# Hybrid layer step with stick-breaking attention and a state-space branch

A Trainium2 kernel in Tile, and a series of changes to it. Each change is traced through the code, then its result is given.

The kernel projects 1024 prompt and 32 sample tokens through 24 weight chunks, with every operand split into a high and a low part for three-term TensorE products. `pipeline()` walks the attention units (pair p, head h, block j): `s1_unit` makes the weights with sigmoids and a product scan, and `s3_unit` transposes them and queues their value matmuls in `pvq`, which `push_pv` and `w_tiles` empty in order. `weave` interleaves these units with fill work by the cost of each yield; the fills are the remaining projections, then `ssm_half`, which stores the state-space part of the output in `yp_d`. The last block multiplies `att_d` by its half of w_out, adds `yp_d`, normalizes and stores `y_out` in nine row blocks. Tracked dependences place all semaphores, and each pool tag hands its slots out in the order of first writes.

## The inputs

The reference program's inputs, by name, type and shape:

~~~text
x_prompt: float32 [1, 1024, 1024]
x_sample: float32 [1, 32, 1024]
cache_k: float32 [1, 1, 1024, 8, 64]
cache_v: float32 [1, 1, 1024, 8, 64]
state_ssm_re: float32 [1, 1, 32, 64]
state_ssm_im: float32 [1, 1, 32, 64]
ln_g: float32 [1, 1024]
w_in: float32 [1, 1024, 3072]
ssm_a_re: float32 [1, 32, 64]
ssm_a_im: float32 [1, 32, 64]
ssm_log_dt: float32 [1, 32]
ssm_b_re: float32 [1, 32, 64, 16]
ssm_b_im: float32 [1, 32, 64, 16]
ssm_c_re: float32 [1, 32, 16, 64]
ssm_c_im: float32 [1, 32, 16, 64]
ssm_d: float32 [1, 512]
w_glu: float32 [1, 512, 512]
b_glu: float32 [1, 512]
g_att: float32 [1, 512]
g_ssm: float32 [1, 512]
w_out: float32 [1, 1024, 1024]
final_g: float32 [1024]
~~~

## The kernel

This version passes the check below. Parts that the changes do not touch are left out, as marked.

~~~python
import math
from contextlib import ExitStack
import concourse.bass as bass
import concourse.tile as tile
from concourse import mybir
from concourse._compat import with_exitstack
F32 = mybir.dt.float32
F32R = mybir.dt.float32r
BF = mybir.dt.bfloat16
I32 = mybir.dt.int32
AF = mybir.ActivationFunctionType
OP = mybir.AluOpType
D = 1024
TP = 1024
TS = 32
T = TP + TS
H = 8
KT = D // 128
EPS = 1e-6
TC = [(0, 256), (256, 384), (640, 416)]
NM = 416
NCH = 133
NB = 134
NK = 25
RSA = (1, 11, 13)
RSW = (14, 6, 6)
RSS = (9, 13, 17)
PST = 34
TMB = 1
WDVE = 1
PAY = 0
WAIT = {"W": 2, "U": 8, "b": 2, "S": 2, "glu": (14, 8, 8), "T": 2, "y": 14}
MAGIC = 12582912.0
TURN = 6.2831845
NEG = -1e30
CW = 1057
RATIO = (1.4, 1.4, 1.4, 1.4, 1.4, 1.4, 1.4, 1.4)
VIRT = 0.0
LAG = 2
DY = 1500.0
WY = 500.0
DEC = [(2, 0, 3), (3, 0, 3)]
@with_exitstack
def hymba_step(ctx, tc, xT, xn, w_in, ln_g, kcT, vc, w_glu, b_glu, w_out, g_att, g_ssm, final_g,
               prm, h0, bmat, cvec, cbd, dsk, consts_in,
               y_out, kT_out, vT_out, st_out):
    nc = tc.nc
    const = ctx.enter_context(tc.tile_pool(name="const", bufs=1))
    big = ctx.enter_context(tc.tile_pool(name="big", bufs=1))
    wst = ctx.enter_context(tc.tile_pool(name="wst", bufs=2))
    dram = ctx.enter_context(tc.tile_pool(name="dram", bufs=1, space=bass.MemoryType.DRAM))
    psum = ctx.enter_context(tc.tile_pool(name="psum", bufs=1, space=bass.MemoryType.PSUM))
    ctx.enter_context(tc.manual_schedule())
    def pt(tag, n):
        return psum.tile([128, 512], F32, name=tag, tag=tag, bufs=n)
    def p_pj():
        return pt("pj", 2)
    def p_z():
        return pt("z", 2)
    def p_tr():
        return pt("tr", 2)
    def p_pv():
        return pt("pv", 2)
    def act(out, in_, f=AF.Copy, **kw):
        nc.scalar.activation(out, in_, f, **kw)
    def tt(out, a, b, op, eng=None):
        (eng or nc.vector).tensor_tensor(out, a, b, op)
# ... lines 68 to 72 left out
    lng = const.tile([128, KT], F32, name="lng")
    nc.sync.dma_start(lng, ln_g)
    xh = big.tile([128, KT, T], F32R, name="xh")
    xl = big.tile([128, KT, T], F32R, name="xl")
    raw_t, hi_t, lo_t = {}, {}, {}
    NWC = 24
    def w_load(ci):
        r = wst.tile([128, KT // 2, 128], F32, name="w_raw")
        nc.scalar.dma_start(r, w_in[ci // 2][:, KT // 2 * (ci % 2):KT // 2 * (ci % 2 + 1)])
        raw_t[ci] = r
    def w_split(ci, eng=None):
        if ci % 2 == 0:
            hi_t[ci // 2] = wst.tile([128, KT, 128], F32R, name="w_hi")
            lo_t[ci // 2] = wst.tile([128, KT, 128], F32R, name="w_lo")
# ... lines 87 to 91 left out
    V, QK, GA = (10, 11, 16, 20), (8, 13, 17, 21), (12, 15, 19, 23)
    ident = const.tile([128, 128], F32, name="ident")
    identb = const.tile([128, 128], BF, name="identb")
    maskb = const.tile([128, 160], BF, name="maskb")
    ones = const.tile([128, 1], F32, name="ones")
    nc.vector.memset(ones, 1.0)
    mhalf = const.tile([128, 1], F32, name="mhalf")
    nc.vector.memset(mhalf, -0.5)
    gatt = const.tile([128, 4], F32, name="gatt")
    gssm = const.tile([128, 4], F32, name="gssm")
    bglu = const.tile([128, 4], F32, name="bglu")
    rsA = const.tile([128, 9], F32, name="rsA")
    rsS = const.tile([128, 9], F32, name="rsS")
    Q = {}
    def open_pair0():
        p0 = ctx.enter_context(tc.tile_pool(name="p0", bufs=1))
        Q["A"] = p0.tile([128, TP], F32R, name="qA")
        Q["K"] = p0.tile([128, TP], F32R, name="kA")
        qB[0] = p0.tile([128, TP], F32R, name="qB0")
        kB[0] = p0.tile([128, TP], F32R, name="kB0")
        kL[0] = p0.tile([128, TP], F32R, name="kL0")
        vS[0] = p0.tile([128, 8, 256], F32R, name="vS0")
        for nm in ("BDh", "BDl"):
            Q[nm] = p0.tile([128, 4, 128], F32R, name=nm)
            nc.gpsimd.memset(Q[nm].bitcast(F32), 0.0)
        Q["KSh"] = p0.tile([128, 4, TS], F32R, name="KSh")
        Q["KSl"] = p0.tile([128, 4, TS], F32R, name="KSl")
        for nm in ("VSh", "VSl"):
            Q[nm] = p0.tile([TS, 4, 128], F32R, name=nm)
        Q["p"] = p0
        Q["sqA"] = p0.tile([128, T], F32, name="sqA")
    qB, kB, kL, vS = {}, {}, {}, {}
    kvst = ctx.enter_context(tc.tile_pool(name="kvst", bufs=2))
    ssm_d = dram.tile([128, 4, T], F32, name="ssm_d")
    att_d = dram.tile([128, 4, T], F32, name="att_d")
    tga_d = dram.tile([128, 4, TP], F32, name="tga_d")
    yp_d = dram.tile([T, D], F32, name="yp_d")
    def rsqrt(out, src, inv_n, t1, t2):
        g = nc.gpsimd
        ts(t1, src, inv_n, EPS, OP.mult, OP.add, g)
        tt(out, t1, mhalf[:t1.shape[0]].to_broadcast(list(t1.shape)), OP.pow, g)
        tt(t2, out, out, OP.mult, g)
        tt(t2, t2, t1, OP.mult, g)
        ts(t2, t2, -0.5, 1.5, OP.mult, OP.add, g)
        tt(out, out, t2, OP.mult, g)
    def sums(rs, sq):
        pp = p_tr()
        s_, a_, b_ = rsc, rst[:, 0], rst[:, 1]
        nc.vector.memset(s_, 1.0)
        for b in range(9):
            n = min(128, T - 128 * b)
            nc.tensor.matmul(pp[:n, b:b + 1], sq[:, 128 * b:128 * b + n], ones,
                             start=True, stop=True)
        nc.vector.tensor_copy(s_[:, 0:8], pp[:, 0:8])
        nc.vector.tensor_copy(s_[0:TS, 8:9], pp[0:TS, 8:9])
        rsqrt(rs, s_, 1.0 / 512, a_, b_)
    s2 = ExitStack()
    ss = s2.enter_context(tc.tile_pool(name="ss", bufs=1))
    pin = ss.tile([128, 3, 16], F32, name="pin")
    nc.sync.dma_start(pin, prm)
    xTr = xT.rearrange("(k p) t -> p k t", p=128)
    rsx = const.tile([128, T], F32, name="rsx")
    xin = tc.tile_pool(name="xin", bufs=1, side="right")
    xp = xin.__enter__()
    xr = {}
    def x_load(i):
        t0, n = TC[i]
        xr[i] = xp.tile([128, KT, n], F32, name=f"xr{i}")
        for k in range(0, KT, 4):
            nc.sync.dma_start(xr[i][:, k:k + 4], xTr[:, k:k + 4, t0:t0 + n])
    def x_split(i, k):
        t0, n = TC[i]
        c = xh[:, k, t0:t0 + n]
        act(c, xr[i][:, k], scale=lng[:, k:k + 1])
        nc.vector.scalar_tensor_tensor(xl[:, k, t0:t0 + n], xr[i][:, k], lng[:, k:k + 1], c,
                                       OP.mult, OP.subtract)
    def x_sq(i):
        act(xr[i], xr[i], AF.Square)
    rsc = const.tile([128, 9], F32, name="rsc")
    rst = const.tile([128, 2, 9], F32, name="rst")
# ... lines 172 to 202 left out
    w0 = ss.tile([128, KT, 128], F32, name="w0", tag="U", bufs=2)
    for h in range(2):
# ... lines 205 to 207 left out
        if h == 0:
            xr[0] = xp.tile([128, KT, n], F32, name="xr0")
# ... lines 210 to 214 left out
    cst = ss.tile([128, 160], F32, name="cst", tag="V", bufs=2)
# ... lines 216 to 230 left out
    def spawn(g):
        tasks.append([0, g])
# ... lines 233 to 244 left out
    def p_c():
        n_b[0] += 1
        return p_pv() if n_b[0] % 3 == 2 else p_pj()
    def after(f, m):
        if m >= 0:
            yield f"{f}{m}"
    n_b = [0]
    later = []
    def run_later():
        for f in list(later):
            f[0] -= 1
        while later and later[0][0] <= 0:
            later.pop(0)[1]()
    def proj(ci, evac, bank=p_pj):
        wh, wl = hi_t.pop(ci), lo_t.pop(ci)
        for i, (t0, n) in enumerate(TC):
            ps = bank()
            for k in range(KT):
                for a, b, f in ((wh, xh, 0), (wh, xl, 1), (wl, xh, 2)):
                    nc.tensor.matmul(ps[:, :n], a[:, k], b[:, k, t0:t0 + n],
                                     start=(k == 0 and f == 0), stop=(k == KT - 1 and f == 2))
                if i < 2 and k == 4 and ci + 1 < NWC:
                    w_split(2 * ci + 2 + i, nc.vector if ci < WDVE else None)
                if k == 1 and i and 2 * ci + 2 + i < 2 * NWC:
                    w_load(2 * ci + 2 + i)
                yield 3 * (n + 6) / 2.4
                run_later()
            evac(i, t0, n, ps)
        yield 0.0
    def scaled(i, t0, n, ps, st):
        o = st.tile([128, NM], F32, name="kv_out")
        tt(o[:, :n], ps[:, :n], rsx[:, t0:t0 + n], OP.mult)
        return o
    def flush():
        while later:
            run_later()
    def split_q(p, st):
        def evac(i, t0, n, ps):
            m = min(n, TP - t0)
            c = slice(t0, t0 + m)
            qo = scaled(i, t0, n, ps, st)
            qa, qb = Q["A"], qB[p % 2]
            act(qa[0:64, c], qo[0:64, :m])
            act(qb[64:128, c], qo[64:128, :m])
            tt(qa[64:128, c], qo[0:64, :m], qa[0:64, c], OP.subtract)
            tt(qb[0:64, c], qo[64:128, :m], qb[64:128, c], OP.subtract)
            if m < n:
                for hh in range(2):
                    r = slice(64 * hh, 64 * hh + 64)
                    s = 32 * (2 * (p % 2) + hh)
                    act(Q["BDh"][r, p, s:s + 32], qo[r, m:n])
                    tt(Q["BDl"][r, p, s:s + 32], qo[r, m:n], Q["BDh"][r, p, s:s + 32], OP.subtract)
        return evac
    def split_k(p, st):
        def evac(i, t0, n, ps):
            m = min(n, TP - t0)
            c = slice(t0, t0 + m)
            ko = scaled(i, t0, n, ps, st)
            nc.sync.dma_start(kT_out[p * 128:(p + 1) * 128, t0:t0 + n], ko[:, :n])
            ka, kb, kl = Q["K"], kB[p % 2], kL[p % 2]
            act(ka[0:64, c], ko[0:64, :m])
            act(kb[64:128, c], ko[64:128, :m])
            tt(kl[0:64, c], ko[0:64, :m], ka[0:64, c], OP.subtract)
            tt(kl[64:128, c], ko[64:128, :m], kb[64:128, c], OP.subtract)
            act(ka[64:128, c], ko[0:64, :m])
            act(kb[0:64, c], ko[64:128, :m])
            if m < n:
                act(Q["KSh"][:, p], ko[:, m:n])
                tt(Q["KSl"][:, p], ko[:, m:n], Q["KSh"][:, p], OP.subtract)
        return evac
    def split_v(p, st):
        def evac(i, t0, n, ps):
            vo = scaled(i, t0, n, ps, st)
            nc.sync.dma_start(vT_out[p * 128:(p + 1) * 128, t0:t0 + n], vo[:, :n])
            def fin():
                m = min(n, TP - t0)
                nb = m // 128
                pp = p_tr()
                for b in range(nb):
                    nc.tensor.transpose(pp[:, b * 128:(b + 1) * 128], vo[:, b * 128:(b + 1) * 128], ident)
                if m < n:
                    nc.tensor.transpose(pp[0:TS, nb * 128:(nb + 1) * 128], vo[:, m:n], ident)
                b0 = t0 // 128
                stack_v(vS[p % 2][:, b0:b0 + nb], pp[:, :nb * 128].rearrange("p (b c) -> p b c", b=nb))
                if m < n:
                    e = pp[0:TS, nb * 128:(nb + 1) * 128]
                    act(Q["VSh"][:, p], e)
                    tt(Q["VSl"][:, p], e, Q["VSh"][:, p], OP.subtract)
            later.append([5, fin])
        return evac
# ... lines 335 to 340 left out
    def drain(g):
        for _ in g:
            pass
    def wout_gen():
        for k in range(KT):
            for c in (slice(0, 512), slice(512, 1024)):
                r = wst.tile([128, 512], F32, name="w_raw")
                nc.scalar.dma_start(r, w_out[:, k, c])
                yield 900.0
                act(xh[:, k, c], r)
                tt(xl[:, k, c], r, xh[:, k, c], OP.subtract, nc.gpsimd)
                yield 900.0
    with ExitStack() as s1:
        Y1 = {}
        def open_y1():
# ... lines 356 to 358 left out
            y1 = s1.enter_context(tc.tile_pool(name="y1", bufs=1, side="right"))
            Y1["y"] = y1.tile([128, 4, T], F32, name="y_nat")
            Y1["g"] = y1.tile([128, 4, T], F32, name="tgs")
        h0t = ss.tile([128, 2, 16], F32, name="h0t")
        nc.sync.dma_start(h0t, h0)
        bm = ss.tile([128, 2, 16, 16], F32, name="bm", tag="Y")
        nc.sync.dma_start(bm, bmat)
        dst = ss.tile([128, 32], F32, name="dst")
        nc.sync.dma_start(dst, dsk)
        kidx = ss.tile([128, NK], F32, name="kidx")
        nc.sync.dma_start(kidx, consts_in[:, 288:288 + NK])
        P = ss.tile([128, 24, 16], F32, name="P")
        n_p = [0]
        def pv():
            n_p[0] += 1
            return P[:, n_p[0] - 1]
        gp = nc.gpsimd
        def stt(out, a, sc, b_, o1, o2):
            nc.vector.scalar_tensor_tensor(out, a, sc, b_, o1, o2)
        def exp_(out, x, t1, t2):
# ... lines 379 to 400 left out
            ki = ss.tile([128, 16], I32, name="ki")
# ... lines 402 to 404 left out
        hpi = ss.tile([128, 1], F32, name="hpi")
        nc.vector.memset(hpi, math.pi / 2)
        def sincos(s_out, c_out, u, t1):
            act(s_out, u, AF.Sin, scale=TURN)
            stt(t1, u, -1.0, u, OP.mult, OP.min)
            act(c_out, t1, AF.Sin, scale=TURN, bias=hpi)
# ... lines 411 to 418 left out
        def cm(*a):
            for _ in cms(*a):
                pass
        PW = ss.tile([128, 2, 16, 9], F32, name="PW")
        bb = ss.tile([128, 2, 16, 16], F32, name="bb")
        fin = ss.tile([128, 4, 16], F32, name="fin")
        m8, ph, pl, p8 = pv(), pv(), pv(), pv()
        PWn = ss.tile([128, 16, 9], F32, name="PWn")
# ... lines 427 to 478 left out
        def params_c():
            t9 = ss.tile([128, 16, 8], F32, name="t9", tag="Ms")
# ... lines 481 to 486 left out
        def params_d():
# ... lines 488 to 498 left out
            tb = ss.tile([128, 16, 16], F32, name="tb", tag="tW")
# ... lines 500 to 504 left out
        M = {m: {} for m in range(4)}
        RT = ss.tile([128, 2, 16, NK], F32, name="RT")
        def angles():
            u = ss.tile([128, 16, NK], F32, name="ang_u", tag="bst")
            v = ss.tile([128, 16, NK], F32, name="ang_v", tag="W")
# ... lines 510 to 532 left out
        def s_tables(m):
# ... lines 534 to 537 left out
            cb = ss.tile([128, 2, 4, 32], F32, name="cb")
            nc.sync.dma_start(cb, cbd[:, :, g])
            cv = ss.tile([128, 2, 4, 16], F32, name="cv")
# ... lines 541 to 543 left out
            tv = ss.tile([128, 4, 8, 16], F32, name="tV")
            sh = [128, 4, 8, 16]
            yield "pd"
            W = ss.tile([128, 2, 4, 8, 16], F32, name="W")
            t = ss.tile([128, 4, 8, 16], F32, name="tW")
# ... lines 549 to 559 left out
            rot = z["rot"] = ss.tile([128, 2, 4, NB], F32, name="rot", bufs=2)
# ... lines 561 to 567 left out
            dec = z["dec"] = ss.tile([128, 4, NB], F32, name="dec", bufs=2)
# ... lines 569 to 573 left out
            V = z["V"] = ss.tile([128, 2, 4, 8, 16], F32, name="V", bufs=2)
# ... lines 575 to 581 left out
        def s_mats(m):
# ... lines 583 to 587 left out
            WT = ss.tile([128, 2, 4, 128], F32, name="WT")
# ... lines 589 to 602 left out
            Ms = ss.tile([128, 16, 8], F32, name="Ms")
            act(Ms, pm[:, :128].rearrange("p (g c) -> p c g", c=16))
            yield 1
            dd = ss.tile([128, 16, 8], F32, name="dd")
# ... lines 607 to 610 left out
            md = dram.tile([128, 128], F32, name="md", bufs=2)
# ... lines 612 to 615 left out
            Tm = ss.tile([128, 8, 128], F32, name="Tm", bufs=TMB)
# ... lines 617 to 622 left out
        def u_evac(m):
            uj = ss.tile([128, 8, NCH], F32, name="uj", bufs=2)
            nc.gpsimd.memset(uj[:, :, 128:129], 0.0)
            def evac(i, t0, n, ps):
# ... lines 627 to 631 left out
                if i == 2:
                    ud = dram.tile([8, 128, NCH], F32, name="ud", bufs=4)
# ... lines 634 to 637 left out
        UD = {}
        def u_load(m):
# ... lines 640 to 642 left out
            U = ss.tile([128, 8, NCH], F32, name="U", bufs=2)
# ... lines 644 to 646 left out
        def s_states(m):
# ... lines 648 to 654 left out
            b = ss.tile([128, 2, 4, NB], F32, name="bst")
# ... lines 656 to 665 left out
            E = ss.tile([128, 2, 4, NB], F32, name="E")
            t = ss.tile([128, 4, NB], F32, name="st_t")
# ... lines 668 to 688 left out
        def s_out(m):
# ... lines 690 to 696 left out
            Y = ss.tile([128, 8, NCH], F32, name="Y")
# ... lines 698 to 713 left out
            yd = dram.tile([128, 8, NCH], F32, name="yd", bufs=2)
            nc.sync.dma_start(yd, Y)
            yj = ss.tile([128, 8, NCH], F32, name="yj", tag="uj", bufs=2)
# ... lines 717 to 730 left out
        def at_step(slot, k, f, *a):
            ev.setdefault((slot, k), []).append((f, a))
# ... lines 733 to 754 left out
        def open_glu():
# ... lines 756 to 759 left out
            gl = s1.enter_context(tc.tile_pool(name="gl", bufs=1, side="right"))
            G["p"] = gl
            Y1["sq"] = gl.tile([128, T], F32, name="sqS")
            G["h"] = gl.tile([128, 4, 512], F32R, name="wgh")
            G["l"] = gl.tile([128, 4, 512], F32R, name="wgl")
            ra = gl.tile([128, 3, 512], F32, name="wgra", tag="yh")
            rb = gl.tile([128, 1, 512], F32, name="wgrb", tag="yl")
# ... lines 767 to 776 left out
            def g(i, *a):
                yield f"rs{i}"
                f(i, *a)
            return lambda *a: spawn(g(*a))
        G = {}
        YH = {}
        def glu_y(i):
            t0, n = TC[i]
            gl = G["p"]
            yh = gl.tile([128, 4, NM], F32R, name="yh")
            yl = gl.tile([128, 4, NM], F32R, name="yl")
# ... lines 788 to 790 left out
        def glu(i):
# ... lines 792 to 796 left out
            for m in range(4):
# ... lines 798 to 802 left out
                sg = G["p"].tile([128, NM], F32, name="sg", bufs=2)
# ... lines 804 to 826 left out
        def until(f):
            while f not in done:
                assert tasks
                tick()
# ... lines 831 to 844 left out
    at = s3.enter_context(tc.tile_pool(name="at", bufs=1))
    qB[1] = at.tile([128, TP], F32R, name="qB1")
    kB[1] = at.tile([128, TP], F32R, name="kB1")
    kL[1] = at.tile([128, TP], F32R, name="kL1")
    vS[1] = at.tile([128, 8, 256], F32R, name="vS1")
    NC_ = 2
    cbuf = [at.tile([128, CW], F32, name=f"cb{i}") for i in range(NC_)]
# ... lines 852 to 857 left out
    attS = at.tile([128, 4, TS], F32, name="attS")
    tgaS = at.tile([128, 4, TS], F32, name="tgaS")
    tga = {}
    SC = 1.0 / 8.0
# ... lines 862 to 869 left out
    def beta(n):
        if n <= 512:
            return at.tile([128, 512], F32, name="betaS", bufs=2)
        return at.tile([128, CW - 1], F32, name="betaL", bufs=4)
    def c_tile():
        n_c[0] += 1
        return cbuf[n_c[0] % NC_]
    def s1_unit(p, h, j, out):
# ... lines 878 to 882 left out
        for t in (2 * j, 2 * j + 1):
            n = 128 * (t + 1)
            c, be = c_tile(), beta(n if t % 2 else n + 128)
            out.append(be)
            o = CW - 1 - n
            qs = slice(128 * t, 128 * t + 128)
            for s0 in range(0, nm, 512):
                e = min(s0 + 512, nm)
                w = min(e, n) - s0
                mms = [(q[:, qs], k[:, s0:e], e - s0), (q[r, qs], kL[p % 2][r, s0:e], e - s0)]
                z_tile(mms, w, (c[:, o + s0:o + s0 + w], be[:, s0:s0 + w]),
                       maskb[:, 0:128] if s0 + w == n else None)
                if fin is not None:
                    s1_fin(*fin)
                    fin = None
# ... lines 898 to 903 left out
        nc.vector.tensor_tensor_scan(cc[:, ::-1], cc[:, ::-1], cc[:, ::-1], 1.0, OP.mult, OP.bypass)
        tt(be[:, :n], be[:, :n], c[:, o + 1:CW], OP.mult)
    pvq = []
    n_g = [0, 0]
    n_w = [0]
    def pop_pv():
        _, c, f = pvq.pop(0)
        f()
        return c
    def push_pv(ids, cost, f):
        pvq.append((min(ids), cost, f))
        c = 0.0
        while len(pvq) > LAG:
            c += pop_pv()
        return c
    def w_tiles():
        n_w[0] += 1
        while any(i <= n_w[0] - 3 for i, _, _ in pvq):
            pop_pv()
        return (at.tile([128, 512], F32R, name="wth", bufs=3), at.tile([128, 512], F32R, name="wtl", bufs=3))
    def wt_split(pp, c0, n, nk=128):
        wh, wl = w_tiles()
        if c0:
            for w in (wh, wl):
                nc.gpsimd.memset(w[:, 0:c0].bitcast(F32), 0.0)
        act(wh[:nk, c0:n], pp[:nk, c0:n])
        tt(wl[:nk, c0:n], pp[:nk, c0:n], wh[:nk, c0:n], OP.subtract)
        return wh, wl
    def s3_unit(p, h, j, ba, bb_):
        nblk = 2 * (j + 1)
        vs = vS[p % 2]
        st = {"n": 0}
        if h == 1:
            n_g[0] += 1
            while n_g[1] < n_g[0] - 2:
                pop_pv()
            tg = at.tile([128, 256], F32, name="tg", bufs=2)
            nc.sync.dma_start(tg, tga_d[:, p, 256 * j:256 * j + 256])
        def pv_mm(blocks, wh, wl):
            def f():
                if st["n"] == 0:
                    st["ps"] = p_pv()
                for kb, c0 in blocks:
                    for w in (wh, wl):
                        nc.tensor.matmul(st["ps"][:, 0:256], vs[:, kb, 128 * h:128 * h + 128], w[:, c0:c0 + 256],
                                         start=(st["n"] == 0), stop=(st["n"] == 2 * nblk - 1))
                        st["n"] += 1
                if st["n"] == 2 * nblk:
                    end()
            return f
        def end():
            if h == 0:
                attT[p, j] = at.tile([128, 256], F32, name="attT", bufs=4)
            a = attT[p, j]
            main = slice(64 * h, 64 * h + 64)
            oth = slice(64 - 64 * h, 128 - 64 * h)
            ps = st["ps"]
            act(a[main], ps[oth, 0:256])
            tt(a[main], ps[main, 0:256], a[main], OP.add)
            if h == 1:
                c = slice(256 * j, 256 * j + 256)
                add_sq(p, c, a)
                nc.vector.scalar_tensor_tensor(a, a, gatt[:, p:p + 1], tg, OP.mult, OP.mult)
                nc.sync.dma_start(att_d[:, p, c], a)
                n_g[1] += 1
                if j == 1:
                    flags.add(f"att{p}")
        for kp in range(j + 1):
            last = kp == j
            k0, k1 = 2 * kp, 2 * kp + 1
            if last:
                lay = [(bb_, k1, 128), (ba, k0, 256), (bb_, k0, 384)]
                blocks = [(k1, 0), (k0, 256)]
            else:
                lay = [(ba, k0, 0), (bb_, k0, 128), (ba, k1, 256), (bb_, k1, 384)]
                blocks = [(k0, 0), (k1, 256)]
            pp = p_tr()
            for b, kb, c0 in lay:
                nc.tensor.transpose(pp[:, c0:c0 + 128], b[:, 128 * kb:128 * kb + 128], ident)
            wh, wl = wt_split(pp, 128 if last else 0, 512)
            yield 121 * len(lay)
            yield push_pv([n_w[0]], 4 * 262 / 2.4, pv_mm(blocks, wh, wl))
    def chain(*gs):
        for g in gs:
            r = yield from g
        return r
    kraw = {}
    def k_load(qd, i):
        p = 2 * qd + i % 2
        kraw[i] = at.tile([128, 512], F32, name="kc_raw", bufs=2)
        nc.sync.dma_start(kraw[i], kcT[p * 128:(p + 1) * 128, 512 * (i // 2):512 * (i // 2) + 512])
    def v_load(qd, i):
        kraw[i] = at.tile([128, 2, 256], F32, name="kc_raw", bufs=2)
        nc.sync.dma_start(kraw[i], vc[256 * i:256 * i + 256, 256 * qd:256 * qd + 256]
                          .rearrange("(b k) c -> k b c", k=128))
    def decode_s1(qd, out):
        c, be = c_tile(), beta(CW - 1)
        out.append(be)
        sp = {}
        def split(i):
            sp[i] = w_tiles()
            kr = kraw.pop(i)
            act(sp[i][0], kr)
            tt(sp[i][1], kr, sp[i][0], OP.subtract)
            if i < 2:
                k_load(qd, i + 2)
            else:
                v_load(qd, i - 2)
        split(0)
        yield 400.0
        for i in range(4):
            p = 2 * qd + i % 2
            if i < 3:
                split(i + 1)
            if i % 2 == 0:
                ps = p_z()
            kh, kl = sp.pop(i)
            bh, bl = Q["BDh"][:, p], Q["BDl"][:, p]
            for n, (a, b) in enumerate(((bh, kh), (bl, kh), (bh, kl))):
                nc.tensor.matmul(ps, a, b, start=(i % 2 == 0 and n == 0), stop=(i % 2 == 1 and n == 2))
            if i % 2:
                sg = slice(512 * (i // 2), 512 * (i // 2) + 512)
                act(c[:, sg], ps, AF.Sigmoid, scale=-SC)
                act(be[:, sg], ps, AF.Sigmoid, scale=SC)
            yield DY
        mms = []
        for p in (2 * qd, 2 * qd + 1):
            bh, bl, kh, kl = Q["BDh"][:, p], Q["BDl"][:, p], Q["KSh"][:, p], Q["KSl"][:, p]
            mms += [(bh, kh, 32), (bl, kh, 32), (bh, kl, 32)]
        z_tile(mms, 32, (c[:, 1024:1056], be[:, 1024:1056]), maskb[:, 128:160])
        yield 7 * 55.0
        s1_fin(c, be, CW - 1)
    def decode_s3(qd, be):
        st = {"n": 0}
        def mm(blocks, wh, wl, vh, vl, nk, last=False):
            def f():
                if st["n"] == 0:
                    st["ps"] = p_pv()
                for i, b in enumerate(blocks):
                    ws = slice(128 * b, 128 * b + 128)
                    for n, (w, v) in enumerate(((wh, vh), (wl, vh), (wh, vl))):
                        nc.tensor.matmul(st["ps"][:, 0:256], w[0:nk, ws], v[0:nk, 256 * i:256 * i + 256],
                                         start=(st["n"] == 0), stop=(last and n == 2))
                        st["n"] += 1
                if last:
                    R = kvst.tile([128, NM], F32, name="kv_out")
                    for i in range(4):
                        r = slice(32 * i, 32 * i + 32)
                        act(R[r, 0:64], st["ps"][r, 64 * i:64 * i + 64])
                    st["R"] = R
            return f
        def end():
            pp = p_tr()
            nc.tensor.transpose(pp[0:64, 0:128], st["R"][:, 0:64], ident)
            pr = pp[0:64, 0:128].rearrange("p (a h q) -> p h a q", h=2, q=32)
            for h in range(2):
                act(attS[64 * h:64 * h + 64, 2 * qd:2 * qd + 2], pr[:, h])
            for p in (2 * qd, 2 * qd + 1):
                a = attS[:, p]
                add_sq(p, slice(TP, T), a)
                nc.vector.scalar_tensor_tensor(a, a, gatt[:, p:p + 1], tgaS[:, p], OP.mult, OP.mult)
                nc.sync.dma_start(att_d[:, p, TP:T], a)
            flags.add(f"dec{qd}")
        for g in range(3):
            nb = 4 if g < 2 else 1
            nk = 128 if g < 2 else TS
            pp = p_tr()
            for b in range(nb):
# ... lines 1072 to 1076 left out
            if g == 2:
                q2 = slice(2 * qd, 2 * qd + 2)
                yield push_pv([idw], 3 * 110.0, mm([0], wh, wl, Q["VSh"][:, q2].rearrange("p a c -> p (a c)"),
                                                   Q["VSl"][:, q2].rearrange("p a c -> p (a c)"), TS, True))
                break
            for i in (2 * g, 2 * g + 1):
                vh, vl = w_tiles()
                vr = kraw.pop(i).rearrange("p b c -> p (b c)")
                act(vh, vr)
                tt(vl, vr, vh, OP.subtract)
                if i < 2:
                    v_load(qd, i + 2)
                yield DY / 2
                yield push_pv([idw, n_w[0]], 6 * 110.0, mm([2 * (i % 2), 2 * (i % 2) + 1], wh, wl, vh, vl, 128))
        yield push_pv([1 << 30], 150.0, end)
    def pipeline():
        units = []
        for p in range(4):
            for h in range(2):
                for j in (3, 0, 2, 1):
                    units.append((p, h, j))
                    if (p, h, j) in DEC:
                        units.append(("dec", DEC.index((p, h, j))))
        live = []
        def tail(u, out):
            if u[0] == "dec":
                yield from decode_s3(u[1], out[0])
            else:
                yield from s3_unit(*u, *out)
        for i, u in enumerate(units + [None, None]):
            out = []
            if u is None:
                first = iter(())
                n1 = 0
            elif u[0] == "dec":
                first = decode_s1(u[1], out)
                n1 = 6
            else:
                p, h, j = u
                if (h, j) == (0, 3):
                    yield f"qkv{p}"
                ratio[0] = RATIO[2 * p + h]
                first = s1_unit(p, h, j, out)
                n1 = 2 * (1 + j // 2)
            second, n3 = iter(()), 0
            if len(live) == 2 or u is None:
                v = live.pop(0)
                second = tail(*v)
                n3 = 13 if v[0][0] == "dec" else 2 * v[0][2] + 2
            if units[i + 1:i + 2] and units[i + 1] and units[i + 1][0] == "dec":
                k_load(units[i + 1][1], 0)
                k_load(units[i + 1][1], 1)
            a = b = 0
            e1 = e3 = False
            yield VIRT
            while not (e1 and e3):
                if not e1 and (e3 or a * n3 <= b * n1):
                    a += 1
                    x = next(first, None)
                    e1 = x is None
                else:
                    b += 1
                    x = next(second, None)
                    e3 = x is None
                if x is not None:
                    yield x
            if u is not None:
                live.append((u, out))
                if u[0] != "dec" and u[1:] == (0, 1):
                    flags.add(f"A{u[0]}")
        while pvq:
            yield pop_pv()
    def add_sq(p, c, a):
        s = Q["sqA"]
        if p == 0:
            tt(s[:, c], a, a, OP.mult, nc.gpsimd)
        else:
            t = kvst.tile([128, NM], F32, name="kv_out")
            n = c.stop - c.start
            tt(t[:, :n], a, a, OP.mult, nc.gpsimd)
            tt(s[:, c], s[:, c], t[:, :n], OP.add, nc.gpsimd)
    def ga_evac(p, st):
        def evac(i, t0, n, ps):
            m = min(n, TP - t0)
            zo = scaled(i, t0, n, ps, st)
            sg = st.tile([128, NM], F32, name="kv_out")
            act(sg[:, :n], zo[:, :n], AF.Sigmoid)
            tt(sg[:, :n], sg[:, :n], zo[:, :n], OP.mult)
            nc.sync.dma_start(tga_d[:, p, t0:t0 + m], sg[:, :m])
            if m < n:
                nc.vector.tensor_copy(tgaS[:, p], sg[:, m:n])
        return evac
    def flag(f):
        flags.add(f)
        yield 0.0
    def need(f):
        yield f
    def weave(main, fill):
        wait = [None, False]
        def step():
            if wait[0] is not None:
                if wait[0] not in flags:
                    return None
                wait[0] = None
            try:
                c = next(fill)
            except StopIteration:
                wait[1] = True
                return None
            if isinstance(c, str):
                wait[0] = c
                return 0.0
            return c
        have = 0.0
        for c in main:
            if isinstance(c, str):
                while c not in flags:
                    assert step() is not None, c
                have = 0.0
                continue
            have = min(have + c * ratio[0], 4000.0)
            while have > 0 and not wait[1]:
                d = step()
                if d is None:
                    break
                have -= d
        while not wait[1]:
            assert step() is not None or wait[1]
    wr = {}
    def wout_load(k):
        if k % 4 in (1, 2):
            wr[k] = wst.tile([128, D], F32, name="wraw2", tag=("w_hi", "w_lo")[k % 4 - 1])
            nc.scalar.dma_start(wr[k], w_out[:, k])
            return
        for c in range(2):
            wr[k, c] = wst.tile([128, 512], F32, name="w_raw")
            nc.scalar.dma_start(wr[k, c], w_out[:, k, 512 * c:512 * c + 512])
    def wout_split(k):
        full = wr.pop(k, None)
        for c in range(2):
            cs = slice(512 * c, 512 * c + 512)
            r = full[:, cs] if full is not None else wr.pop((k, c))
            act(xh[:, k, cs], r)
            tt(xl[:, k, cs], r, xh[:, k, cs], OP.subtract, nc.gpsimd if c else None)
            yield WY
    def blk(b):
        return min(128, T - 128 * b), slice(128 * b, min(T, 128 * b + 128))
    B = {}
    def open_out():
        p0 = Q["p"]
        B["O"] = p0.tile([128, 2, 4, 128], F32, name="O", tag="kL0")
        B["S"] = p0.tile([128, 2, 2, 4, 128], F32R, name="S", tag="vS0")
        B["x"] = [p0.tile([128, D], F32, name=f"x{i}", tag=t) for i, t in enumerate(("qB0", "kB0"))]
        yield 0.0
    def o_load(d, b):
        n, tsl = blk(b)
        nc.sync.dma_start(B["O"][:, b % 2, :, :n], d[:, :, tsl])
    def x_load_(d, b):
        n, tsl = blk(b)
        nc.sync.dma_start(B["x"][b % len(B["x"])][:n], d[tsl])
    def out_split(b):
        n, _ = blk(b)
        o, S = B["O"][:, b % 2, :, :n], B["S"][:, b % 2]
        act(S[:, 0, :, :n], o)
        tt(S[:, 1, :, :n], o, S[:, 0, :, :n], OP.subtract)
    def out_half(br, rs, b, bank):
        n, _ = blk(b)
        S, x = B["S"][:, b % 2], B["x"][b % len(B["x"])]
        for hf in range(2):
            cs = slice(512 * hf, 512 * hf + 512)
            ps = bank()
            for k in range(4):
                for f, (s_, w) in enumerate(((0, xh), (1, xh), (0, xl))):
                    nc.tensor.matmul(ps[:n], S[:, s_, k, :n], w[:, 4 * br + k, cs],
                                     start=(k == 0 and f == 0), stop=(k == 3 and f == 2))
                yield 3 * 518 / 2.4
            nc.vector.scalar_tensor_tensor(x[:n, cs], ps[:n], rs[:n, b:b + 1], x[:n, cs], OP.mult, OP.add)
    def wout_pre():
        for k in (4, 5, 6):
            wout_load(k)
        yield 0.0
    def ssm_half():
        for b in range(2):
            o_load(ssm_d, b)
            x_load_(xn, b)
        out_split(0)
        yield from wout_split(4)
        wout_load(7)
        for k in (5, 6, 7):
            yield from wout_split(k)
        B["x"] += [wst.tile([128, D], F32, name=f"x{i}", tag=t) for i, t in ((2, "w_hi"), (3, "w_lo"))]
        for b in range(9):
            n, tsl = blk(b)
            if b < 8:
                out_split(b + 1)
            if b + 2 < 9:
                o_load(ssm_d, b + 2)
                x_load_(xn, b + 2)
            if b < 4:
                wout_load(b)
            for i, c in enumerate(out_half(1, rsS, b, p_pj)):
                yield c
                if i == 3:
                    if b:
                        ssm_store(b - 1)
                    if b < 4:
                        yield from wout_split(b)
        ssm_store(8)
    def ssm_store(b):
        n, tsl = blk(b)
        nc.sync.dma_start(yp_d[tsl], B["x"][b % 4][:n])
    fills = [proj(V[1], split_v(1, kvst)), proj(GA[0], ga_evac(0, kvst)), need("A0"),
             proj(QK[1], split_q(1, kvst)), proj(QK[1] + 1, split_k(1, kvst)), flag("qkv1")]
    for p in (2, 3):
        fills += [proj(GA[p - 1], ga_evac(p - 1, kvst)), need(f"att{p - 2}"), proj(V[p], split_v(p, kvst)),
                  need(f"A{p - 1}"), proj(QK[p], split_q(p, kvst)), proj(QK[p] + 1, split_k(p, kvst)),
                  flag(f"qkv{p}")]
    fills += [wout_pre(), proj(GA[3], ga_evac(3, kvst)), need("att2"), open_out(), ssm_half()]
    flags.add("qkv0")
    weave(pipeline(), chain(*fills))
    sums(rsA, Q["sqA"])
    s3.close()
    with ExitStack() as s4:
        ou = s4.enter_context(tc.tile_pool(name="ou", bufs=1))
        gf = ou.tile([128, D], F32, name="gf")
        nc.sync.dma_start(gf, bass.AP(tensor=final_g.tensor, offset=final_g.offset, ap=[[0, 128], [1, D]]))
        B["O"] = ou.tile([128, 2, 4, 128], F32, name="O")
        for b in range(2):
            o_load(att_d, b)
            x_load_(yp_d, b)
        out_split(0)
        n_o = [0]
        def bank():
            n_o[0] += 1
            return p_z() if n_o[0] % 2 else p_pj()
        def finish(b):
            n, tsl = blk(b)
            y = B["x"][b % 4]
            s2_ = ou.tile([128, 4], F32, name="s2_", bufs=2)
            sq = ou.tile([128, D], F32, name="sqy", bufs=2)
            nc.scalar.activation(sq[:n], y[:n], AF.Square, accum_out=s2_[:n, 0:1])
            rsqrt(s2_[:n, 1:2], s2_[:n, 0:1], 1.0 / D, s2_[:n, 2:3], s2_[:n, 3:4])
            nc.vector.scalar_tensor_tensor(y[:n], y[:n], s2_[:n, 1:2], gf[:n], OP.mult, OP.mult)
        def store(b):
            n, tsl = blk(b)
            nc.sync.dma_start(y_out[tsl], B["x"][b % 4][:n])
        for b in range(9):
            if b < 8:
                out_split(b + 1)
            if b + 2 < 9:
                o_load(att_d, b + 2)
                x_load_(yp_d, b + 2)
            for i, _ in enumerate(out_half(0, rsA, b, bank)):
                if i == 4 and b:
                    store(b - 1)
            finish(b)
        store(8)
def _layout(i):
    import numpy as np
    f = np.float32
    A = {k: np.asarray(v) for k, v in i.items()}
    x = np.concatenate([A["x_prompt"][0], A["x_sample"][0]], 0)
    perm = np.concatenate([m * 128 + np.arange(128).reshape(8, 16).T.reshape(-1) for m in range(4)])
    w = A["w_in"][0]
    q, k, v, ga, u, gs = [w[:, 512 * j:512 * j + 512] for j in range(6)]
    u, gs = u[:, perm], gs[:, perm]
    c = lambda a, m: a[:, 128 * m:128 * m + 128]
    order = [c(u, m) for m in range(4)] + [c(gs, m) for m in range(4)] + [c(q, 0), c(k, 0), c(v, 0)]
    for p in range(1, 4):
        order += [c(v, 1), c(ga, 0)] if p == 1 else [c(ga, p - 1), c(v, p)]
        order += [c(q, p), c(k, p)]
    order += [c(ga, 3)]
    w_in = np.stack([a.reshape(8, 128, 128).transpose(1, 0, 2) for a in order])
    w_glu = A["w_glu"][0][perm][:, perm].reshape(4, 128, 512).transpose(1, 0, 2)
    wo = A["w_out"][0]
    w_out = np.concatenate([wo[:512], wo[512:][perm]], 0).reshape(8, 128, 1024).transpose(1, 0, 2)
    col = lambda a: a.reshape(-1, 128).T
    pair = lambda a: a.reshape(16, 2, 64).transpose(1, 2, 0).reshape(128, 16)
    prm = np.stack([pair(A["ssm_a_re"][0]), pair(A["ssm_a_im"][0]),
                    pair(np.repeat(A["ssm_log_dt"][0][:, None], 64, 1))], 1)
    h0 = np.stack([pair(A["state_ssm_re"][0, 0]), pair(A["state_ssm_im"][0, 0])], 1)
    pairc = lambda a: a.reshape(16, 2, 64, 16).transpose(1, 2, 0, 3).reshape(128, 16, 16)
    bmat = np.stack([pairc(A["ssm_b_re"][0]), pairc(A["ssm_b_im"][0])], 1)
    ct = [A[n][0].transpose(0, 2, 1) for n in ("ssm_c_re", "ssm_c_im")]
    cvec = np.stack([pairc(a) for a in ct], 1)
    cbd = np.zeros((128, 2, 16, 2, 16), f)
    for g2 in range(2):
        cbd[64 * g2:64 * g2 + 64, :, :, g2] = cvec[64 * g2:64 * g2 + 64]
    dsk = np.zeros((128, 32), f)
    dsk[112:128] = A["ssm_d"][0].reshape(32, 16).T
    cst = np.zeros((128, 288 + NK), f)
    cst[:, 0:128] = np.eye(128)
    r = np.arange(128)
    cst[:, 128:256] = np.where(r[None, :] >= r[:, None], NEG, 0.0)
    cst[:, 256:288] = np.where(r[None, :32] >= (r % 32)[:, None], NEG, 0.0)
    cst[:, 288:] = np.concatenate([np.arange(16), 16 * np.arange(9)])
    return {
        "xT": x.T, "xn": x, "w_in": w_in, "ln_g": col(A["ln_g"][0]),
        "kcT": A["cache_k"][0, 0].reshape(1024, 512).T, "vc": A["cache_v"][0, 0].reshape(1024, 512),
        "w_glu": w_glu, "b_glu": col(A["b_glu"][0][perm]), "w_out": w_out,
        "g_att": col(A["g_att"][0]), "g_ssm": col(A["g_ssm"][0][perm]), "final_g": A["final_g"],
        "prm": prm, "h0": h0, "bmat": bmat, "cvec": cvec, "cbd": cbd.reshape(128, 2, 16, 32),
        "dsk": dsk, "consts_in": cst,
    }
_OUTS = [("y_out", (T, D)), ("kT_out", (512, T)), ("vT_out", (512, T)), ("st_out", (128, 4, 16))]
def kernel(**inputs):
# ... lines 1383 to 1387 left out
    for name, a in _layout(inputs).items():
        a = np.ascontiguousarray(a)
        arrays[f"in_{name}"] = a
        args.append(nc.dram_tensor(f"in_{name}", a.shape, mybir.dt.from_np(a.dtype), kind="ExternalInput").ap())
    for name, shape in _OUTS:
        args.append(nc.dram_tensor(name, shape, F32, kind="ExternalOutput").ap())
# ... lines 1394 to 1404 left out
~~~

## The check

Each version is built for the chip and then run in the instruction-level simulator with its race detector on. The run must end, and the outputs must be finite and agree with the reference within bounds. A version can fail by a data race (a PSUM bank conflict among them), a semaphore race, a deadlock, NaN or inf, wrong values, a read of memory that it has not written, or a refusal by the build. The simulator fills memory that was never written with NaN and refuses most reads of bytes that still belong to an earlier tile. Tile gives a tile its slot at its first write; tiles of one tag take their slots in the order in which the code first writes them, while other ready work may be reordered; a deadlock over slots is found when the kernel is built.

## Change 1, to the kernel above

~~~diff
--- before.py
+++ after.py
@@ -1025,7 +1025,7 @@
                 sg = slice(512 * (i // 2), 512 * (i // 2) + 512)
                 act(c[:, sg], ps, AF.Sigmoid, scale=-SC)
                 act(be[:, sg], ps, AF.Sigmoid, scale=SC)
-            yield DY
+            yield 3 * 216.0
         mms = []
         for p in (2 * qd, 2 * qd + 1):
             bh, bl, kh, kl = Q["BDh"][:, p], Q["BDl"][:, p], Q["KSh"][:, p], Q["KSl"][:, p]
@@ -1084,9 +1084,9 @@
                 vr = kraw.pop(i).rearrange("p b c -> p (b c)")
                 act(vh, vr)
                 tt(vl, vr, vh, OP.subtract)
-                if i < 2:
-                    v_load(qd, i + 2)
-                yield DY / 2
+                if i < 3:
+                    v_load(qd, i + 1)
+                yield 400.0
                 yield push_pv([idw, n_w[0]], 6 * 110.0, mm([2 * (i % 2), 2 * (i % 2) + 1], wh, wl, vh, vl, 128))
         yield push_pv([1 << 30], 150.0, end)
     def pipeline():
@@ -1110,7 +1110,7 @@
                 n1 = 0
             elif u[0] == "dec":
                 first = decode_s1(u[1], out)
-                n1 = 6
+                n1 = 9
             else:
                 p, h, j = u
                 if (h, j) == (0, 3):
~~~

The change shortens the decode yields, sets n1 to 9 for decode units, and makes decode_s3 call v_load(qd, i + 1) for i < 3. Two things are to be checked: whether pvq issues the matmuls reading a wth/wtl pair before matmuls that need that slot's next tile from split, and whether kraw and the two kc_raw slots hold the right block at each kraw.pop(i).

`wth` and `wtl` have three slots, and `w_tiles` pops entries with ids up to `n_w[0] - 3`. Beside `decode_s1` runs the tail of a j = 1 unit, n3 = 4. With n1 = 9 the test `a * n3 <= b * n1` gives this order: `split(0)` takes pair 1, the tail pair 2, `split(1)` pair 3 before pair 1's matmuls, `split(2)` pair 4 before pair 3's matmuls, the tail pushes pair 2, `split(3)` takes pair 5. Pair 4 finds pair 1 read, and the tail's pair 6 finds pair 4 read. The push reads `n_w[0]` after the yield, so pair 2's entry carries pair 4's id and pair 5's `w_tiles` leaves it queued: pair 2 keeps its slot, and pair 5's slot is freed by pair 3's matmuls, which the code wrote before `split(3)`. Pair 2's value matmuls come behind pair 5's own matmuls, but pair 5 needs nothing of them, and the wait closes no cycle.

`split(2)` and `split(3)` leave V blocks 0 and 1 in the two `kc_raw` slots. `kraw.pop(0)` yields block 0; after its reads `v_load(qd, 1)` loads block 1 again into a free slot, and `kraw[1]` names that tile. The first copy has no reader, so it holds nothing back. Pops 1, 2 and 3 each take the block that `v_load(qd, i + 1)` loaded one step earlier, and its predecessor is read before the next load.

Verdict: it passes the check.

Result: the version passed the check.

## Change 2, to the kernel above

~~~diff
--- before.py
+++ after.py
@@ -934,9 +934,6 @@
         vs = vS[p % 2]
         st = {"n": 0}
         if h == 1:
-            n_g[0] += 1
-            while n_g[1] < n_g[0] - 2:
-                pop_pv()
             tg = at.tile([128, 256], F32, name="tg", bufs=2)
             nc.sync.dma_start(tg, tga_d[:, p, 256 * j:256 * j + 256])
         def pv_mm(blocks, wh, wl):
~~~

The change removes the n_g[0] increment and the pop_pv loop at the start of an h == 1 s3_unit, leaving the n_g definition and the increment in end(). Two things are to be checked: whether each tg load finds one of two slots released by an end() that does not depend on work behind that load, and whether push_pv and w_tiles alone issue pending pvq entries early enough.

In a pair the h == 1 units come as j = 3, 0, 2, 1. With LAG = 2, `pvq` holds the last j = 3 entry and the j = 0 entry when j = 2 writes its load, so both `tg` slots are held. The j = 3 `end()` is written at the next `push_pv`, after one `yield 121 * len(lay)`: 484 × 1.4 = 678 of fill. In pairs 0 to 2 that is at most three steps of `proj(GA[p + 1], ...)` and one evac; with that evac `zo` and `sg` would fill `kv_out`, and `add_sq`, which takes a `kv_out` tile only in pairs 1 and 2 of these, would reuse `zo`'s slot, which no DMA holds. In pair 3 it is `ssm_half`, begun during h == 0, whose `o_load(ssm_d, b + 2)` is first read eight steps of 647.5 later. `end()` thus waits on nothing behind the load.

The j = 1 load comes after j = 2's second push has written j = 0's `end()`. `w_tiles` pops ids up to `n_w[0] - 3`, matching three `wth` slots. `pvq` is popped in order, so units open their `p_pv` tiles in turn, and `while pvq:` empties the rest.

Verdict: it passes the check.

Result: the version passed the check.

## Change 3, to the kernel above

~~~diff
--- before.py
+++ after.py
@@ -1317,20 +1317,7 @@
             nc.scalar.activation(sq[:n], y[:n], AF.Square, accum_out=s2_[:n, 0:1])
             rsqrt(s2_[:n, 1:2], s2_[:n, 0:1], 1.0 / D, s2_[:n, 2:3], s2_[:n, 3:4])
             nc.vector.scalar_tensor_tensor(y[:n], y[:n], s2_[:n, 1:2], gf[:n], OP.mult, OP.mult)
-        def store(b):
-            n, tsl = blk(b)
-            nc.sync.dma_start(y_out[tsl], B["x"][b % 4][:n])
-        for b in range(9):
-            if b < 8:
-                out_split(b + 1)
-            if b + 2 < 9:
-                o_load(att_d, b + 2)
-                x_load_(yp_d, b + 2)
-            for i, _ in enumerate(out_half(0, rsA, b, bank)):
-                if i == 4 and b:
-                    store(b - 1)
-            finish(b)
-        store(8)
+            nc.sync.dma_start(y_out[tsl], y[:n])
 def _layout(i):
     import numpy as np
     f = np.float32
~~~

The change replaces the store helper and the closing loop over the nine blocks with a y_out DMA placed at the end of finish. Two things are to be checked: whether finish(b), preceded by out_half(0, rsA, b, bank), runs for every block so that all of y_out is written, and whether out_split, o_load and x_load_ are issued for every block before its use.

`finish(b)` is a nested function whose body now ends with `nc.sync.dma_start(y_out[tsl], y[:n])`. The line after it is `def _layout(i):`, so `hymba_step` ends there. The removed `for b in range(9):` held the only call of `finish`, and the removed `store` held the only other write to `y_out`. Defining `finish` issues no instruction: of the nine row blocks, eight of 128 rows and one of 32, none is stored.

Before the definitions, `for b in range(2):` issues `o_load(att_d, b)` and `x_load_(yp_d, b)` for blocks 0 and 1, and `out_split(0)` splits block 0. Blocks 2 to 8 of `att_d` and `yp_d` are never loaded, and the call `out_half(0, rsA, b, bank)` is gone, so the attention half is never added either.

The stores to `kT_out` and `vT_out` in `split_k` and `split_v` are untouched. All 1056 rows of `y_out` are memory that was never written, which the simulator fills with NaN.

Verdict: it produces NaN or inf.

Result: the version produced NaN or inf.

~~~text
output 0 (1, 1024, 1024): relative error nan (under 2e-2 is asked for); farthest at (0, 0, 0): nan for -17.89032745361328; 1048576 of 1048576 elements are not finite
output 1 (1, 32, 1024): relative error nan (under 2e-2 is asked for); farthest at (0, 0, 0): nan for -1.2047767639160156; 32768 of 32768 elements are not finite
output 2 (1, 1, 1024, 8, 64): relative error 4.385e-07 (under 2e-2 is asked for); farthest at (0, 0, 411, 0, 3): -3.5090579986572266 for -3.509053945541382
output 3 (1, 1, 1024, 8, 64): relative error 4.396e-07 (under 2e-2 is asked for); farthest at (0, 0, 997, 3, 4): -1.6740370988845825 for -1.6740412712097168
output 4 (1, 1, 32, 64): relative error 5.883e-07 (under 2e-2 is asked for); farthest at (0, 0, 18, 11): 0.024340424686670303 for 0.024340393021702766
[cut]
~~~
